# A change to a kernel

A Trainium2 kernel in raw Bass. Each change is traced through the code before it is run; then its result is given, and at the end why.

## The inputs

From the reference program:

~~~python
D_MODEL = 1024
BATCH = 1
SEQ = 512
DEPTH = 1
D_BRANCH = 512
N_BRANCHES = 3
EPS = 1e-6
GMLP_CHUNK = 128
GMLP_GROUPS = 4
GMLP_GDIM = D_BRANCH // GMLP_GROUPS
GLA_HEADS = 4
GLA_DK = D_BRANCH // 2 // GLA_HEADS
GLA_DV = D_BRANCH // GLA_HEADS
GLA_GATE_RANK = 16
GLA_GATE_TAU = 16.0
GLA_CHUNK = 64
DSA_HEADS = 4
DSA_HDIM = D_BRANCH // DSA_HEADS
DSA_IDX_HEADS = 4
DSA_IDX_DIM = 64
DSA_QBLOCK = 128
DSA_TOPK_MAX = 256
N_BUCKETS = 32
MAX_DISTANCE = 128
N_GROUPS = 4
EXPERTS_PER_GROUP = 4
N_EXPERTS = N_GROUPS * EXPERTS_PER_GROUP
D_EXPERT = 256
TOPK_IN_GROUP = 2
IN_SIZES = (
    D_BRANCH, D_BRANCH,
    GLA_HEADS * GLA_DK, GLA_HEADS * GLA_DK,
    GLA_HEADS * GLA_DV, GLA_HEADS * GLA_DV,
    GLA_GATE_RANK,
    DSA_HEADS * DSA_HDIM, DSA_HEADS * DSA_HDIM, DSA_HEADS * DSA_HDIM,
    DSA_IDX_HEADS * DSA_IDX_DIM, DSA_IDX_DIM, DSA_IDX_HEADS,
    N_BRANCHES * D_MODEL,
)
N_IN = sum(IN_SIZES)
N_META = 16
BLOCK_Q = 128
META_PAD = BLOCK_Q - N_META
def setup_inputs(seed=0):
    out = dict(first_inputs(seed))
    for name, value in second_inputs(seed + 1).items():
        if name != "x":
            out[name + "_2"] = value
    return out
def setup_inputs(seed=0):
    import zlib
    import numpy as np
    out = dict(_drawn_inputs(seed))
    spreads = {}
    factors = {'gmlp_ln_g': 4.503,
     'gmlp_ln_b': 22.964,
     'gmlp_b_s': 2.959,
     'gla_b_gate': 6.052,
     'gla_norm_g': 3.163,
     'dsa_qnorm_g': 8.0,
     'dsa_knorm_g': 8.0,
     'b_branch_gate': 4.775,
     'b_group': 51.369,
     'b_router': 44.499,
     'b_forget_2': 4.888,
     'g_ffn2_post_2': 3.684,
     'rel_bias': 4.629}
    for name, (base, spread) in spreads.items():
        noise = np.random.default_rng([zlib.crc32(name.encode()), seed]).standard_normal(out[name].shape)
        drawn = base * np.exp(spread * noise) if base else spread * noise
        out[name] = __import__('jax').numpy.asarray(drawn.astype(out[name].dtype))
    for name, factor in factors.items():
        out[name] = (out[name] * factor).astype(out[name].dtype)
    return out
~~~

## The kernel

This version passes the check below. Parts that the changes do not touch are left out, as marked.

~~~python
from contextlib import ExitStack
import numpy as np
import concourse.bass as bass
from concourse import mybir
F32 = mybir.dt.float32
F32R = mybir.dt.float32r
ALU = mybir.AluOpType
ACT = mybir.ActivationFunctionType
AX = mybir.AxisListType.X
P = 128
D = 1024
SQ_OWN = 3
KT = D // P
SEQ = 512
META = 16
TALL = SEQ + META
# ... lines 17 to 20 left out
RING = 3
CH = 2048
SLOTS = 4
TOPK = 128
# ... lines 25 to 33 left out
CHUNK = 64
SUB = 16
D_FF = 2816
FF_UNITS = D_FF // 256
# ... lines 38 to 59 left out
        self.eng, self.ready, self.free = eng, ready, free
        self.g = 0
        self.more = 0
    def claim(self):
        if self.g >= SLOTS:
            self.eng.wait_ge(self.free[self.g % SLOTS], self.g // SLOTS + self.more)
        return self.g % SLOTS
    def made(self, ins):
        ins.then_inc(self.ready[self.g % SLOTS], 1)
        self.g += 1
    def arrive(self):
        self.eng.wait_ge(self.ready[self.g % SLOTS], self.g // SLOTS + 1 + self.more)
        return self.g % SLOTS
    def release(self, ins):
        ins.then_inc(self.free[self.g % SLOTS], 1)
        self.g += 1
    def skip(self, n=1):
        self.g += n
    def wait_released(self, g):
        self.eng.wait_ge(self.free[g % SLOTS], g // SLOTS + 1 + self.more)
# ... lines 80 to 83 left out
        self.eng, self.sem, self.n, self.more = eng, sem, 0, 0
    def mark(self, ins):
        self.n += 1
        ins.then_inc(self.sem, 1)
        return self.n
    def wait(self, n=None):
        self.eng.wait_ge(self.sem, (self.n if n is None else n) + self.more)
# ... lines 91 to 97 left out
def build(nc, a, one_hot, out):
    with ExitStack() as ctx:
        BASE = 1280
        names = {}
        def at(name, off, shape, dt=F32):
            names[name] = off
            return nc.alloc_sbuf_tensor_at(name, [P] + list(shape), dt, offset=off)
        def sem(name):
            return ctx.enter_context(nc.semaphore(name))
        PS = ctx.enter_context(nc.psum_tensor("PS", [P, SLOTS, 2, 512], F32))
        B = BASE
        w_raw = at("w_raw", B, [RING, CH])
        w_lo = at("w_lo", B, [RING, CH], F32R); B += RING * CH * 4
        w_hi = at("w_hi", B, [RING, CH], F32R); B += RING * CH * 4
        R = at("R", B, [KT, TALL]); B += KT * TALL * 4
        HF_OFF = B
        Hf = at("Hf", B, [KT, TALL]); B += KT * TALL * 4
        HH_AT = B
        HH = at("HH", B, [KT, TALL], F32R); B += KT * TALL * 4
        HL_AT = B
        HL = at("HL", B, [KT, TALL], F32R); B += KT * TALL * 4
# ... lines 119 to 151 left out
        def ar(name, off, shape, dt=F32):
            assert off + int(np.prod(shape)) * 4 <= room, (name, off, room)
            return at(name, A0 + off, shape, dt)
        def hf(name, off, shape, dt=F32):
            assert off + int(np.prod(shape)) * 4 <= 3 * KT * TALL * 4
            return at(name, HF_OFF + off, shape, dt)
# ... lines 158 to 219 left out
        mod_late = ar("mod_late", 86016, [2, KT, 256])
# ... lines 221 to 228 stand in the diff
        permT = ar("permT", 40960, [NTOK, SEQ], F32R)
        ysort = ar("ysort", 0, [NTOK, D])
        XSH = hf("XSH", 0, [NTOK, KT, P], F32R)
        XSL = hf("XSL", 16384, [NTOK, KT, P], F32R)
# ... lines 233 to 250 left out
        for x, off in enumerate([BASE + 16384 * q for q in range(3)] + [A0 + 81920, A0 + 49152, A0 + 16384]):
# ... lines 252 to 278 left out
        free = [sem(f"psum_free{s}") for s in range(SLOTS)]
        w_in_sem = [sem(f"chunk_landed{s}") for s in range(RING)]
        hi_done = sem("chunk_hi_done")
        split = sem("chunk_split")
# ... lines 283 to 306 left out
        hraw_ready = sem("h_ready")
        hh_ready = sem("h_hi_ready")
        hl_ready = sem("h_lo_ready")
        act_link = sem("act_link")
        dve_link = sem("dve_link")
# ... lines 312 to 335 left out
        yh_ready = sem("y_hi_ready")
# ... lines 337 to 342 stand in the diff
        tmh_ready = sem("h2_rows_hi_ready")
# ... lines 344 to 376 left out
        n_p1, n_m1, n_wo = len(P1), 18, 4
        n_ff, n_p2, n_m2 = 3 * FF_UNITS, 12, 12
# ... lines 379 to 381 left out
        KQV = [c0 for _, c0 in P2[:6]]
        FORGET_AT, FOX_FROM = 1, 3
        FOX = [(m, i) for m in range(4) for i in range(NTOK)]
# ... lines 385 to 390 stand in the diff
            if n < MOD1:
# ... lines 392 to 394 left out
        def _(sp):
            count = [0, 0]
            def load(src, shape_k, n, more=0):
                c = count[0]
                if c >= RING:
                    sp.wait_ge(begun, c - RING + 2 + more)
                dst = w_raw[:, c % RING, :].rearrange("p (k n) -> p k n", k=shape_k)
                sp.dma_start(dst, src).then_inc(w_in_sem[c % RING], 16)
# ... lines 403 to 405 left out
            def load_mod(n):
# ... lines 407 to 410 left out
                dst, landed, _ = mod_slot(n)
                sp.dma_start(dst, wk("w_mod")[:, :, 256 * n:256 * n + 256]).then_inc(landed, 16)
# ... lines 413 to 463 left out
            def swiglu_loads(gate, up, down, units):
                load(gate(0), KT, 256)
                load(up(0), KT, 256)
                c0 = count[0]
# ... lines 468 to 529 left out
        def _(pool):
# ... lines 531 to 542 left out
            pool.affine_select(out=tri[:, :], in_=ones[:, :], compare_op=ALU.is_ge, fill=0.0, base=0,
                               pattern=[[1, P]], channel_multiplier=-1).then_inc(consts, 1)
            pool.affine_select(out=outside[:, :], in_=outside[:, :], compare_op=ALU.is_ge, fill=OUTSIDE, base=0,
                               pattern=[[-1, P]], channel_multiplier=1).then_inc(consts, 1)
# ... lines 547 to 552 stand in the diff
            for c in range(1, RING):
                split_chunk(c, c)
            rounds = (BEFORE_MOE - RING) // RING
            assert RING * (rounds + 1) == BEFORE_MOE
            with pool.Fori(0, rounds) as i:
                for s in range(RING):
                    split_chunk(RING + s, s, i)
            pool.wait_ge(area_free, 1)
            pool.iota(iota[:, :], pattern=[[1, SEQ]], base=0, channel_multiplier=0,
# ... lines 562 to 573 stand in the diff
            mm = nc.tensor.matmul
            cur = {"c": 0, "more": 0}
            def begin_chunk():
                c = cur["c"]
                pe.wait_ge(split, c + 1 + cur["more"])
                cur["c"] += 1
                cur["fresh"] = True
                return c % RING
            def product(o, l, r, **k):
                ins = mm(o, l, r, **k)
                if cur["fresh"]:
                    ins.then_inc(begun, 1)
                    cur["fresh"] = False
                return ins
# ... lines 588 to 594 left out
            def fm_chunk(nk, mt, rh, rl_, T, after=None):
                s_w = begin_chunk()
                hi = w_hi[:, s_w, :].rearrange("p (k n) -> p k n", k=nk)
                lo = w_lo[:, s_w, :].rearrange("p (k n) -> p k n", k=nk)
                for m in range(mt):
                    s = W.claim()
                    for k in range(nk):
                        cs = slice(P * m, P * m + P)
                        if cur["h"] is not None and m == 0:
                            pe.wait_ge(hl_ready, cur["h"] + k + 1)
                        ins = three(outs_of(s, T), (hi[:, k, cs], lo[:, k, cs]), (rh(k), rl_(k)), k == 0, k == nk - 1)
                    W.made(ins)
                    if after is not None:
                        after(m)
                cur["h"] = None
            def h_operands(t0_, T):
                return (lambda k: HH[:, k, t0_:t0_ + T]), (lambda k: HL[:, k, t0_:t0_ + T])
            def tm_chunk(tiles, after=None):
                s_w = begin_chunk()
                hi = w_hi[:, s_w, :].rearrange("p (k n) -> p k n", k=KT)
                lo = w_lo[:, s_w, :].rearrange("p (k n) -> p k n", k=KT)
                for t, (t_0, tn) in enumerate(tiles):
                    s = W.claim()
                    for k in range(KT):
                        for n, (l, r) in enumerate(((HH, hi), (HH, lo), (HL, hi))):
                            ins = product(PS[0:tn, s, 0, 0:256], l[:, k, t_0:t_0 + tn], r[:, k, :],
                                          start=k == 0 and n == 0, stop=k == KT - 1 and n == 2)
# ... lines 622 to 627 stand in the diff
                G, J = token_groups(T)
# ... lines 629 to 634 left out
            def sum_squares(T, sq, last=KT - 1):
                G, J = token_groups(T)
                s = W.claim()
                for k in range(last + 1):
                    if k == last and last < KT - 1:
                        hcount["sum"] += 1
                        pe.wait_ge(sqsum_ready, hcount["sum"])
                    else:
                        pe.wait_ge(sq_ready, hcount["sq"] + k + 1)
# ... lines 644 to 648 left out
            def spread_root(T):
                hcount["rs"] += 1
                pe.wait_ge(rs_ready, hcount["rs"])
                spread_rms(0, T)
            def norm(T):
                sum_squares(T, Hf, SQ_OWN)
                spread_root(T)
            def await_h(now=True):
                if now:
                    pe.wait_ge(hl_ready, hcount["hl"] + KT)
                else:
                    cur["h"] = hcount["hl"]
                hcount["hl"] += KT
# ... lines 662 to 1016 left out
            def gate_up_half(u, half):
# ... lines 1018 to 1027 left out
                hi = m_hi[x][:, :].rearrange("p (g k f) -> p g k f", g=2, k=4)
                lo = m_lo[x][:, :].rearrange("p (g k f) -> p g k f", g=2, k=4)
# ... lines 1030 to 1042 left out
            def down(u):
                x = chunk_c(u) % M_SLOTS
                blk, ee = u // N_GRP, u % N_GRP
                pe.wait_ge(m_landed[x], 32 * (chunk_c(u) // M_SLOTS + 1))
                pe.wait_ge(at_ready, u + 1)
                if ee == 0 and blk >= 2:
                    pe.wait_ge(y_added, blk - 1)
                w = m_raw[x][:, :].rearrange("p (k n) -> p k n", k=2)
                for k in range(2):
                    for b in range(2):
                        ins = mm(PS[:, 2 + blk % 2, b, :], m_aT[:, k, :], w[:, k, 512 * b:512 * b + 512],
                                 start=ee == 0 and k == 0, stop=ee == N_GRP - 1 and k == 1)
                ins.then_inc(m_used, 1)
# ... lines 1056 to 1066 left out
            for m in range(KT):
                s = W.claim()
                for j in range(NTOK):
                    for n, ys in enumerate((YSH[:, j, :], YSL[j][:, :])):
                        ins = mm(PS[:, s, 0, :], ys[:, P * m:P * m + P], permT[:, j, :],
# ... lines 1072 to 1105 stand in the diff
            tok5 = [(META + P * t, P) for t in range(NTOK)] + [(0, META)]
            full, real = h_operands(0, TALL), h_operands(META, SEQ)
            def fox_logits(m, i):
# ... lines 1109 to 1131 left out
                last = []
                for e in range(2):
                    for cs in cols:
                        c0 = max(cs.start, d0)
# ... lines 1136 to 1141 left out
            def fox_transposes(x):
                m, i = FOX[x]
                pe.wait_ge(pn2_ready, x + 1)
                for part in range(1 if i < NTOK - 1 else 2):
                    s = W.claim()
                    for e in range(2) if i < NTOK - 1 else (part,):
                        src = pr2[:, x % 3, e, :]
# ... lines 1149 to 1151 left out
                        b, c0 = (e, P * (i + 1)) if i < NTOK - 1 else (1, 0)
# ... lines 1153 to 1185 left out
            for n_p, (kind, c0) in enumerate(P2):
# ... lines 1187 to 1202 left out
                else:
                    fm_chunk(KT, 2, *full, TALL, after)
            while at_step["n"] < len(FOX) + 4:
                fox_step()
            merge(2, YH2, YL2, META)
# ... lines 1208 to 1215 stand in the diff
                for half in range(2):
# ... lines 1217 to 1221 left out
            assert cur["c"] == NCHUNK
        @block.scalar
        def _(act):
# ... lines 1225 to 1231 stand in the diff
                return ap if T <= 512 else ap.rearrange("p (b n) -> p b n", b=2)
            def evac(out_, func=ACT.Copy, src=None, **k):
# ... lines 1234 to 1239 left out
            def norm(T, src, shift=None, split=True, tiles=True):
                for k in range(KT):
                    if tiles:
                        W.wait_released(W.g - KT + k)
                    else:
                        n_["r"] += 1
                        act.wait_ge(r_ready, n_["r"])
# ... lines 1247 to 1254 stand in the diff
                        n_["hraw"] += 1
                        act.wait_ge(hraw_ready, n_["hraw"])
# ... lines 1257 to 1260 left out
                    af(HH[:, k, 0:T], Hf[:, k, 0:T], ACT.Copy).then_inc(hh_ready, 1)
            hi = {"c": 0, "rounds": 0}
            def next_hi():
                c = hi["c"]
# ... lines 1265 to 1274 stand in the diff
            for t in range(NTOK):
                L.mark(af(sq_scratch[:, t, :], x_tok[:, t, :], ACT.Square, accum_out=ssq[:, t:t + 1]))
            L.wait()
            af(rsc[:, 0:NTOK], ssq[:, :], ACT.Sqrt, scale=1.0 / D, bias=eps[:, 0:1]).then_inc(root_ready, 1)
            act.wait_ge(cols_ready, 1)
            af(c_act[:, :], C1[:, V1["c"]:V1["c"] + KT], ACT.Silu).then_inc(cact_ready, 1)
            real = lambda k: R[:, k, META:TALL]
            every = lambda k: R[:, k, 0:TALL]
# ... lines 1283 to 1292 left out
            for k in range(KT):
                h, gain, shift = Hf[:, k, 0:SEQ], gain1[:, k:k + 1], modc[:, k:k + 1]
                if k % 2:
                    L(af(h, h, ACT.Identity, bias=shift, scale=gain))
                    af(HH[:, k, 0:SEQ], h, ACT.Copy).then_inc(hh_ready, 1)
                else:
                    af(HH[:, k, 0:SEQ], h, ACT.Identity, bias=shift, scale=gain).then_inc(hh_ready, 1)
# ... lines 1300 to 1302 left out
            af(w_small_hi[:, :, :], w_small[:, :, :], ACT.Copy).then_inc(small_hi, 1)
# ... lines 1304 to 1324 left out
            def gla_out(h):
                evac(og[:, h, :].rearrange("p (c b t) -> p b c t", b=2, t=CHUNK),
                     src=lambda s: PS[:, s, :, 0:SEQ // 2].rearrange("p b (c t) -> p b c t", t=CHUNK))
# ... lines 1328 to 1564 left out
            for t in range(NTOK):
# ... lines 1566 to 1569 left out
                af(TMH[:, t, :, :].rearrange("p k (m a) -> p m a k", a=16),
                   PS[:, s, :, :].rearrange("p b (m a k) -> p (b m) a k", a=16, k=KT), ACT.Copy).then_inc(tmh_ready, 1)
# ... lines 1572 to 1574 left out
            for k in range(KT):
# ... lines 1576 to 1579 left out
                act.sem_inc(xs_hi, 1)
# ... lines 1581 to 1586 left out
            def block_hi(blk):
                j = act.value_load(sched[0:1, 0, blk:blk + 1], min_val=0, max_val=NTOK - 1)
                af(XBH[:, blk % 2, :, :].rearrange("p k n -> p (k n)"),
                   XSH[:, bass.ds(j, 1), :, :].rearrange("p j k n -> p (j k n)"), ACT.Copy).then_inc(xb_hi, 1)
# ... lines 1591 to 1594 left out
            def silu_of(u):
                act.wait_ge(m_used, chunk_b(u) + 1)
                af(m_sg[:, :], PS[:, 0, u % 2, 0:256], ACT.Silu).then_inc(sg_ready, 1)
            def act_rows(u):
# ... lines 1599 to 1601 left out
                af(m_aT[:, :, :].rearrange("p k n -> p (k n)"), PS[:, 1, u % 2, 0:256], ACT.Copy).then_inc(at_ready, 1)
# ... lines 1603 to 1606 left out
            for n in range(UNITS):
# ... lines 1608 to 1616 left out
                if n % N_GRP == 0 and n // N_GRP >= N_GRP:
                    sorted_y = n // N_GRP - N_GRP
                    act.wait_ge(y_added, sorted_y + N_GRP)
                    af(YSH[:, sorted_y, :], ysort[:, sorted_y, :], ACT.Copy).then_inc(ysh_ready, 1)
            act.wait_ge(y_added, BLOCKS)
            af(YSH[:, NTOK - 1, :], ysort[:, NTOK - 1, :], ACT.Copy).then_inc(ysh_ready, 1)
# ... lines 1623 to 1659 stand in the diff
            def forget():
# ... lines 1661 to 1667 left out
            def fox_exp(x):
# ... lines 1669 to 1671 left out
                for e in range(2):
                    if e == 0 or i == NTOK - 1:
                        s = W.arrive()
                    src = PS[:, s, e, 0:n_all] if i < NTOK - 1 else PS[:, s, :, :].rearrange("p b n -> p (b n)")[:, 0:n_all]
# ... lines 1676 to 1741 left out
            for _ in range(4):
# ... lines 1743 to 1750 stand in the diff
                    s = W.arrive()
                    ins = af(o_tok[:, t, 512 * half:512 * half + 512], ps(s), ACT.Copy)
                    W.release(ins)
                    W.wait_released(W.g - 1)
                    act.sem_inc(o_ready, 1)
        @block.vector
        def _(dve):
            W = PsumWalk(dve, ready, free)
# ... lines 1759 to 1765 stand in the diff
                return ap if T <= 512 else ap.rearrange("p (b n) -> p b n", b=2)
            def h_lo(T):
                for k in range(KT):
# ... lines 1769 to 1774 stand in the diff
                    dve.wait_ge(sq_ready, n_["sq"] + k + 1)
                    ins = tt(total, total, sq[:, k, 0:T], ALU.add)
# ... lines 1777 to 1781 left out
            def norm(T, src, gain, post=None, split=True):
                G, J = token_groups(T)
                add_squares(Hf, T)
                W.wait_released(W.g)
                W.skip()
                v_.reciprocal(rsc[0:G, 0:J], rsc[0:G, 0:J]).then_inc(rs_ready, 1)
                apply_rms(T, src, gain, post, split)
            def apply_rms(T, src, gain, post=None, split=True):
                s = W.arrive()
                for k in range(KT):
# ... lines 1792 to 1794 left out
                    elif post is None:
                        ins.then_inc(hraw_ready, 1)
                    else:
                        L.mark(ins)
                if post is not None:
                    L.wait()
                    W.wait_released(W.g - 1)
                    for k in range(KT):
# ... lines 1803 to 1808 stand in the diff
                n = n_["mod"]
                n_["mod"] += 1
# ... lines 1811 to 1819 left out
                stt(o, raw[:, KT - 1, :], c_act[:, KT - 1:KT], o, ALU.mult, ALU.add).then_inc(macc_ready, 1)
                if n >= MOD1:
                    dve.wait_ge(macc_ready, d + 1)
                    dve.sem_inc(mod_used, 1)
# ... lines 1824 to 1832 left out
            dve.sem_inc(cols_ready, 1)
# ... lines 1834 to 1848 left out
            def mod_sum(n):
                d = mod_dve(n)
                dve.wait_ge(mod_scaled, n - 1)
                v_.tensor_reduce(macc[:, d % 2, :].unsqueeze(2), mod_early[n][:, :, :].rearrange("p k n -> p n k"), AX, ALU.add).then_inc(
# ... lines 1853 to 1879 left out
            def scores(x0):
                for x in range(x0, x0 + 4):
# ... lines 1882 to 1885 left out
                    src = relu_s[:, x % 2, 0:w]
# ... lines 1887 to 1891 left out
            rounds = [(i, r) for i in (1, 2, 3) for r in range(TOPK // 8)]
# ... lines 1893 to 1960 left out
            HEADS = [(dq, eps[:, 2:3]), (dk, C1[:, kn:kn + 1]), (og, C1[:, gn:gn + 1])]
# ... lines 1962 to 2338 left out
            blocks = []
# ... lines 2340 to 2347 left out
            L.wait()
# ... lines 2349 to 2361 left out
            def add_block(blk):
                dve.wait_ge(m_used, chunk_c(N_GRP * blk + N_GRP - 1) + 1)
                y = ysort[:, bass.ds(blocks[blk], 1), :].rearrange("p j n -> p (j n)")
                tt(y, y, PS[:, 2 + blk % 2, :, :].rearrange("p b n -> p (b n)"), ALU.add).then_inc(y_added, 1)
            def sorted_lo(j):
                dve.wait_ge(ysh_ready, j + 1)
                tt(YSL[j][:, :], ysort[:, j, :], YSH[:, j, :].bitcast(F32), ALU.subtract).then_inc(ysl_ready, 1)
# ... lines 2369 to 2387 left out
            sorted_lo(NTOK - 1)
# ... lines 2389 to 2435 stand in the diff
            def c2(n):
                return lambda k: C2[:, 8 * n + k:8 * n + k + 1]
            L.mark(ts(gain1[:, :], C2[:, 8:16], 0.5, None, ALU.mult))
            L.mark(ts(gain2[:, :], C2[:, 40:48], 0.5, None, ALU.mult))
# ... lines 2440 to 2447 stand in the diff
            L.mark(ts(selF[:, :], ones[:, 0:8], 0.0, None, ALU.mult))
            L.mark(v_.tensor_copy(identR[:, :], ident[:, :]))
            L.mark(v_.tensor_copy(outR[:, :], outside[:, :]))
            L.wait()
            for b in range(4):
                L.mark(v_.tensor_copy(selF[32 * b:32 * b + 8, :], ident[32 * b:32 * b + 8, 32 * b:32 * b + 8]))
            L.wait()
            def forget_sums():
# ... lines 2456 to 2464 left out
                dve.sem_inc(negF_ready, 1)
# ... lines 2466 to 2547 left out
            merge([ya2[:, k, :] for k in range(4)] + [pc[:, k, META:TALL] for k in range(4)], YH2, YL2, sg2, mt2, 2)
# ... lines 2549 to 2559 stand in the diff
_INS = ["x", "c", "w_mod", "b_mod", "g_norm1", "g_norm2", "w_in", "gmlp_ln_g", "gmlp_ln_b", "gmlp_w_s", "gmlp_b_s",
# ... lines 2561 to 2582 left out
~~~

## The check

Each version is built for the chip and then run in the instruction-level simulator with its race detector on. The run must end, and the outputs must be finite and agree with the reference within bounds. A version can fail by a data race, a semaphore race, a deadlock, NaN or inf, wrong values, a read of memory that it has not written, or a refusal by the build. The simulator fills memory that was never written with NaN and refuses most reads of bytes that still belong to an earlier tile.

## Change 1, to the kernel above

~~~diff
--- before.py
+++ after.py
@@ -221,8 +221,20 @@
         yacc = ar("yacc", 0, [KT, TALL])
         ah = ar("ah", 16896, [2, 2, TALL], F32R)
         al = ar("al", 25344, [2, 2, TALL], F32R)
-        actf = ar("actf", 33792, [2, TALL])
-        sg = ar("sg", 38016, [2, TALL])
+        sg = hf("sg", 0, [2, TALL])
+        actf = hf("actf", 4224, [2, TALL])
+        fu = hf("fu", 8448, [TALL // 2])
+        fx = hf("fx", 9504, [TALL // 2])
+        fp = hf("fp", 10560, [TALL // 2])
+        HHx = ar("HHx", 33792, [3, 4, TALL // 2], F32R)
+        HLx = ar("HLx", 46464, [3, 4, TALL // 2], F32R)
+        HXr = ar("HXr", 46464, [3, 4, TALL // 2])
+        HLr = at("HLr", HL_AT, [KT, TALL])
+        wx_raw, wx_lo, wx_hi = [], [], []
+        for x, off in enumerate((77824, 90112, 65536)):
+            wx_raw.append(ar(f"wx_raw{x}", off, [3, 4, P]))
+            wx_lo.append(ar(f"wx_lo{x}", off, [3, 4, P], F32R))
+            wx_hi.append(ar(f"wx_hi{x}", off + 6144, [3, 4, P], F32R))
         TMH = ar("TMH", 0, [NTOK, KT, P], F32R)
         TML = ar("TML", 16384, [NTOK, KT, P], F32R)
         perm = ar("perm", 32768, [NTOK, SEQ], F32R)
@@ -337,6 +349,18 @@
         yl_ready = sem("y_lo_ready")
         merged_ready = sem("merged_ready")
         moe_act = sem("swiglu_act_ready")
+        wn_ready = sem("chunk_block_sum_in_place_ready")
+        wx_ready = sem("chunk_extra_blocks_ready")
+        hix_done = sem("chunk_extra_hi_done")
+        splitx = sem("chunk_extra_split")
+        hp_ready = sem("h_block_lo_by_pool_ready")
+        t_ready = sem("h_block_sums_ready")
+        t3_ready = sem("h_block_difference_ready")
+        fp_ready = sem("first_block_product_copied")
+        gate_sum = sem("gate_blocks_summed")
+        gate_silu = sem("gate_silu_done")
+        actf_ready = sem("swiglu_product_ready")
+        ah_ready = sem("swiglu_product_hi_ready")
         area_free = sem("projection_tiles_taken")
         h2_ready = sem("h2_tile_ready")
         iota_ready = sem("iota_ready")
@@ -385,6 +409,18 @@
         NCHUNK = n_p1 + n_m1 + n_wo + n_ff + n_p2 + n_m2 + n_wo + n_ff
         BEFORE_MOE = n_p1 + n_m1 + n_wo
         block = ctx.enter_context(nc.Block())
+        FF_AT = (BEFORE_MOE, BEFORE_MOE + n_ff + n_p2 + n_m2 + n_wo)
+        HH_AT_FF = (2 * KT, 4 * KT + 12)
+        def seven(c):
+            for b in FF_AT:
+                if 0 <= c - b < n_ff - 1:
+                    return c - b < 2 or (c - b - 2) % 3 < 2
+            return False
+        def seven_made(c):
+            return sum(seven(x) for x in range(c))
+        def weight_blocks(w):
+            w = w.rearrange("p (k n) -> p k n", k=KT)
+            return w[:, 0:4, 0:P], w[:, 4:8, 0:P], w[:, 0:4, P:2 * P], w[:, 4:8, P:2 * P]
         def mod_dve(n):
             return n - sum(m < n for m in MOD_PE)
         def mod_slot(n):
@@ -547,6 +583,30 @@
             def split_chunk(c, s, more=0):
                 pool.wait_ge(hi_done, c + 1 + more * RING)
                 pool.tensor_tensor(w_lo[:, s, :], w_raw[:, s, :], w_hi[:, s, :].bitcast(F32), ALU.subtract).then_inc(split, 1)
+            def split_seven(c, s, more=0):
+                split_chunk(c, s, more)
+                pool.wait_ge(hix_done, seven_made(c) + 1 + more * 2)
+                pool.tensor_tensor(wx_lo[s][:, :, :, :], wx_raw[s][:, :, :, :], wx_hi[s][:, :, :, :].bitcast(F32),
+                                   ALU.subtract).then_inc(splitx, 1)
+            def h_blocks(n, T):
+                H, base = T // 2, HH_AT_FF[n]
+                pool.wait_ge(hh_ready, base + KT)
+                pool.tensor_tensor(HL[:, 4:8, 0:H], Hf[:, 4:8, 0:H], HH[:, 4:8, 0:H].bitcast(F32), ALU.subtract).then_inc(hp_ready, 1)
+                pool.tensor_tensor(HXr[:, 1, :, 0:H], Hf[:, 4:8, H:T], Hf[:, 0:4, H:T], ALU.subtract).then_inc(t3_ready, 1)
+                pool.wait_ge(hh_ready, base + KT + 3)
+                pool.wait_ge(t3_ready, n + 1)
+                pool.tensor_tensor(HLx[:, 1, :, 0:H], HXr[:, 1, :, 0:H], HHx[:, 1, :, 0:H].bitcast(F32), ALU.subtract).then_inc(hp_ready, 1)
+                pool.tensor_tensor(HL[:, 4:8, H:T], Hf[:, 4:8, H:T], HH[:, 4:8, H:T].bitcast(F32), ALU.subtract).then_inc(hp_ready, 1)
+            def swiglu_splits(n, T):
+                c = FF_AT[n]
+                split_seven(c, c % RING)
+                split_seven(c + 1, (c + 1) % RING)
+                h_blocks(n, T)
+                with pool.Fori(0, FF_UNITS - 1) as i:
+                    split_seven(c + 2, (c + 2) % RING, i)
+                    split_seven(c + 3, (c + 3) % RING, i)
+                    split_chunk(c + 4, (c + 4) % RING, i)
+                split_chunk(c + n_ff - 1, (c + n_ff - 1) % RING)
             split_chunk(0, 0)
             pool.wait_ge(small_hi, 1)
             pool.tensor_tensor(w_small_lo[:, :, :], w_small[:, :, :], w_small_hi[:, :, :].bitcast(F32), ALU.subtract).then_inc(small_split, 1)
@@ -562,12 +622,15 @@
                       allow_small_or_imprecise_dtypes=True).then_inc(iota_ready, 1)
             pool.affine_select(out=triS[:, :], in_=ones[:, :], compare_op=ALU.is_ge, fill=0.0, base=-1,
                                pattern=[[1, P]], channel_multiplier=-1).then_inc(iota_ready, 1)
-            rounds = (NCHUNK - BEFORE_MOE) // RING
+            swiglu_splits(0, TALL)
+            mixer_at = FF_AT[0] + n_ff
+            rounds = (FF_AT[1] - mixer_at) // RING
             with pool.Fori(0, rounds) as i:
                 for s in range(RING):
-                    split_chunk(BEFORE_MOE + s, s, i)
-            for c in range(BEFORE_MOE + RING * rounds, NCHUNK):
+                    split_chunk(mixer_at + s, (mixer_at + s) % RING, i)
+            for c in range(mixer_at + RING * rounds, FF_AT[1]):
                 split_chunk(c, c % RING)
+            swiglu_splits(1, SEQ)
         @block.tensor
         def _(pe):
             W = PsumWalk(pe, ready, free)
@@ -622,6 +685,33 @@
                     W.made(ins)
                     if after is not None:
                         after(t)
+            xcount = {"n": 0, "more": 0}
+            def seven_products(T, h_from=None):
+                s_w = begin_chunk()
+                H = T // 2
+                w_n = [weight_blocks(w[:, s_w, :]) for w in (w_hi, w_lo)]
+                w_x = [w[s_w] for w in (wx_hi, wx_lo)]
+                h_n, h_x = (HH, HL), (HHx, HLx)
+                left = [[w[0], w[1], w[2], x[:, 0], x[:, 1], w[3], x[:, 2]] for w, x in zip(w_n, w_x)]
+                right = [[h[:, 0:4, 0:H], h[:, 4:8, 0:H], h[:, 0:4, H:T], x[:, 0, :, 0:H], x[:, 1, :, 0:H], x[:, 2, :, 0:H],
+                          h[:, 4:8, H:T]] for h, x in zip(h_n, h_x)]
+                for n in range(7):
+                    if n == 3:
+                        pe.wait_ge(splitx, xcount["n"] + 1 + xcount["more"])
+                        xcount["n"] += 1
+                    if n % 2 == 0:
+                        s = W.claim()
+                    if h_from is not None:
+                        if n in (1, 4, 6):
+                            pe.wait_ge(hp_ready, h_from[1] + (1, 4, 6).index(n) + 1)
+                        else:
+                            pe.wait_ge(hl_ready, h_from[0] + (0, 2, 3, 5).index(n) + 1)
+                    for k in range(4):
+                        for x, (l, r) in enumerate(((0, 0), (0, 1), (1, 0))):
+                            ins = product(PS[:, s, n % 2, 0:H], left[l][n][:, k, :], right[r][n][:, k, :],
+                                          start=k == 0 and x == 0, stop=k == 3 and x == 2)
+                    if n % 2 == 1 or n == 6:
+                        W.made(ins)
             hcount = {"sq": 0, "sum": 0, "hl": 0, "hsq": 0, "mod": 0, "rs": 0}
             cur["h"] = None
             def spread_rms(c0, T):
@@ -1072,34 +1162,33 @@
                                  start=j == 0 and n == 0, stop=j == NTOK - 1 and n == 1)
                 W.made(ins)
             units_done = {"n": 0}
-            def swiglu(units, T, t0_):
-                rh_, rl_ = h_operands(t0_, T)
+            def swiglu(n, units, T):
                 base = units_done["n"]
-                def up():
-                    fm_chunk(KT, 2, rh_, rl_, T)
-                    fm_chunk(KT, 2, rh_, rl_, T)
+                def up(h_from=None):
+                    seven_products(T, h_from)
+                    seven_products(T)
                 def down(n, par, more=0):
                     pe.wait_ge(moe_act, base + n + 1 + more)
                     fm_chunk(2, KT, lambda k: ah[:, par, k, 0:T], lambda k: al[:, par, k, 0:T], T)
-                up()
-                c0, g0 = cur["c"], W.g
+                up((hcount["hl"], 3 * n))
+                hcount["hl"] += 4
+                c0, g0, x0 = cur["c"], W.g, xcount["n"]
                 pairs = (units - 1) // 2
                 with pe.Fori(0, pairs) as i:
-                    cur["c"], W.g = c0, g0
-                    cur["more"], W.more = i * 6, i * 6
+                    cur["c"], W.g, xcount["n"] = c0, g0, x0
+                    cur["more"], W.more, xcount["more"] = i * 6, i * 8, i * 4
                     for par in range(2):
                         up()
                         down(par, par, i * 2)
-                cur["c"], W.g = c0 + 6 * pairs, g0 + 24 * pairs
-                cur["more"], W.more = 0, 0
+                cur["c"], W.g, xcount["n"] = c0 + 6 * pairs, g0 + 32 * pairs, x0 + 4 * pairs
+                cur["more"], W.more, xcount["more"] = 0, 0, 0
                 for n in range(2 * pairs, units):
                     if n + 1 < units:
                         up()
                     down(n, n % 2)
                 units_done["n"] += units
             norm(TALL)
-            await_h(now=False)
-            swiglu(FF_UNITS, TALL, 0)
+            swiglu(0, FF_UNITS, TALL)
             norm(TALL)
             norm(TALL)
             await_h(now=False)
@@ -1208,8 +1297,7 @@
             out_projection()
             norm(SEQ)
             norm(SEQ)
-            await_h(now=False)
-            swiglu(FF_UNITS, SEQ, 0)
+            swiglu(1, FF_UNITS, SEQ)
             norm(SEQ)
             pe.wait_ge(r_done, 1)
             for t in range(NTOK):
@@ -1225,7 +1313,7 @@
             W = PsumWalk(act, ready, free)
             L = Link(act, act_link)
             af = nc.scalar.activation
-            n_ = {"r": 0, "hraw": 0, "hh": 0, "hn": 0, "lg": 0, "ysrc": 0, "merged": 0, "std": 0}
+            n_ = {"r": 0, "hraw": 0, "hh": 0, "hn": 0, "lg": 0, "ysrc": 0, "merged": 0, "std": 0, "t": 0, "t3": 0, "ff": 0}
             def ps(s, T=SEQ):
                 return PS[:, s, 0, 0:T] if T <= 512 else PS[:, s, 0:2, 0:T // 2]
             def sv(ap, T):
@@ -1247,8 +1335,30 @@
                     af(Hf[:, k, 0:T], src(k), ACT.Square).then_inc(sq_ready, 1)
                 root(T)
                 W.skip(1)
-                if split:
+                if split == "blocks":
+                    split_blocks(T)
+                elif split:
                     shift_and_split(T, shift)
+            def split_blocks(T):
+                H = T // 2
+                for k in range(KT):
+                    if k < KT - 1:
+                        n_["hraw"] += 1
+                        act.wait_ge(hraw_ready, n_["hraw"])
+                    else:
+                        W.wait_released(W.g - 1)
+                    w = H if k < 4 else T
+                    af(HH[:, k, 0:w], Hf[:, k, 0:w], ACT.Copy).then_inc(hh_ready, 1)
+                act.wait_ge(t_ready, n_["t"] + 1)
+                af(HH[:, 0:4, H:T], HLr[:, 0:4, H:T], ACT.Copy).then_inc(hh_ready, 1)
+                act.wait_ge(t_ready, n_["t"] + 2)
+                af(HHx[:, 0, :, 0:H], HXr[:, 0, :, 0:H], ACT.Copy).then_inc(hh_ready, 1)
+                act.wait_ge(t3_ready, n_["t3"] + 1)
+                af(HHx[:, 1, :, 0:H], HXr[:, 1, :, 0:H], ACT.Copy).then_inc(hh_ready, 1)
+                act.wait_ge(t_ready, n_["t"] + 3)
+                af(HHx[:, 2, :, 0:H], HXr[:, 2, :, 0:H], ACT.Copy).then_inc(hh_ready, 1)
+                n_["t"] += 3
+                n_["t3"] += 1
             def shift_and_split(T, shift=None):
                 for k in range(KT):
                     if k < KT - 1:
@@ -1265,10 +1375,16 @@
                 if c >= NCHUNK:
                     return
                 rounds = hi["rounds"]
-                act.wait_ge(w_in_sem[c % RING], 16 * (c // RING + 1) + rounds * 16)
+                if seven(c):
+                    act.wait_ge(wn_ready, seven_made(c) + 1 + rounds * 2)
+                else:
+                    act.wait_ge(w_in_sem[c % RING], 16 * (c // RING + 1) + rounds * 16)
                 if c >= RING:
                     act.wait_ge(begun, c - 1 + rounds * RING)
                 af(w_hi[:, c % RING, :], w_raw[:, c % RING, :], ACT.Copy).then_inc(hi_done, 1)
+                if seven(c):
+                    act.wait_ge(wx_ready, seven_made(c) + 1 + rounds * 2)
+                    af(wx_hi[c % RING][:, :, :, :], wx_raw[c % RING][:, :, :, :], ACT.Copy).then_inc(hix_done, 1)
                 hi["c"] += 1
             act.wait_ge(x_in, 16)
             act.wait_ge(consts, CONSTS)
@@ -1623,37 +1739,45 @@
             for _ in range(2):
                 next_hi()
             W.skip(KT)
-            def swiglu(units, T, last=False):
-                def gates(waits):
-                    b = W.g
+            def swiglu(units, T):
+                base = n_["ff"]
+                def silu(n):
+                    act.wait_ge(gate_sum, base + n + 1)
+                    af(sg[:, :, 0:T], sg[:, :, 0:T], ACT.Silu).then_inc(gate_silu, 1)
+                def product_hi(n, par):
+                    act.wait_ge(actf_ready, base + n + 1)
+                    af(ah[:, par, :, 0:T], actf[:, :, 0:T], ACT.Copy).then_inc(ah_ready, 1)
+                def first_product():
+                    s = W.arrive()
+                    af(fp[:, 0:T // 2], PS[:, s, 0, 0:T // 2], ACT.Copy).then_inc(fp_ready, 1)
+                    W.skip(4)
+                def unit(n, par):
+                    first_product()
                     next_hi()
-                    for m in range(2):
-                        if waits:
-                            W.wait_released(b - 10 + m)
-                        s = W.arrive()
-                        W.release(af(sv(sg[:, m, 0:T], T), ps(s, T), ACT.Silu))
+                    silu(n)
+                    first_product()
                     next_hi()
-                    W.skip(2)
-                gates(False)
-                g0, c0 = W.g, hi["c"]
-                W.wait_released(g0 - 2)
-                W.wait_released(g0 - 1)
-                pairs = (units - 1) // 2 - last
+                    product_hi(n, par)
+                unit(0, 0)
+                c0, g0 = hi["c"], W.g
+                pairs = (units - 1) // 2 - 1
                 with act.Fori(0, pairs) as i:
-                    W.g, W.more = g0, i * 6
                     hi["c"], hi["rounds"] = c0, i * 2
-                    for _ in range(2):
-                        gates(True)
+                    W.g, W.more = g0, i * 8
+                    for par in (1, 0):
+                        unit(i * 2 + (2 - par), par)
                         next_hi()
                         W.skip(KT)
-                W.g, W.more = g0 + 24 * pairs, 0
                 hi["c"], hi["rounds"] = c0 + 6 * pairs, 0
-                for n in range(2 * pairs, units):
-                    if n + 1 < units:
-                        gates(True)
+                W.g, W.more = g0 + 32 * pairs, 0
+                for n in range(2 * pairs + 1, units):
+                    unit(n, n % 2)
                     next_hi()
                     W.skip(KT)
-            norm(TALL, every)
+                next_hi()
+                W.skip(KT)
+                n_["ff"] += units
+            norm(TALL, every, split="blocks")
             swiglu(FF_UNITS, TALL)
             norm(TALL, lambda k: yacc[:, k, 0:TALL], split=False)
             norm(TALL, every, tiles=False)
@@ -1743,8 +1867,8 @@
                 next_hi()
             W.skip(8)
             norm(SEQ, y_real, split=False)
-            norm(SEQ, real, tiles=False)
-            swiglu(FF_UNITS, SEQ, last=True)
+            norm(SEQ, real, tiles=False, split="blocks")
+            swiglu(FF_UNITS, SEQ)
             norm(SEQ, y_real, split=False)
             for t in range(NTOK):
                 for half in range(2):
@@ -1759,7 +1883,7 @@
             L = Link(dve, dve_link)
             v_ = nc.vector
             tt, ts, stt = v_.tensor_tensor, v_.tensor_scalar, v_.scalar_tensor_tensor
-            n_ = {"r": 0, "hh": 0, "mod": 0, "hn": 0, "sq": 0, "p": 0, "y": 0}
+            n_ = {"r": 0, "hh": 0, "mod": 0, "hn": 0, "sq": 0, "p": 0, "y": 0, "fp": 0, "rounds": 0}
             def ps(s, T=SEQ):
                 return PS[:, s, 0, 0:T] if T <= 512 else PS[:, s, 0:2, 0:T // 2]
             def sv(ap, T):
@@ -1769,6 +1893,38 @@
                     n_["hh"] += 1
                     dve.wait_ge(hh_ready, n_["hh"])
                     tt(HL[:, k, 0:T], Hf[:, k, 0:T], HH[:, k, 0:T].bitcast(F32), ALU.subtract).then_inc(hl_ready, 1)
+            def h_blocks(T):
+                H, base = T // 2, n_["hh"]
+                assert base in HH_AT_FF
+                def lo(dst, src, hi_):
+                    tt(dst, src, hi_.bitcast(F32), ALU.subtract).then_inc(hl_ready, 1)
+                dve.wait_ge(hh_ready, base + 4)
+                lo(HL[:, 0:4, 0:H], Hf[:, 0:4, 0:H], HH[:, 0:4, 0:H])
+                n_t = 3 * HH_AT_FF.index(base)
+                tt(HLr[:, 0:4, H:T], Hf[:, 0:4, H:T], Hf[:, 0:4, 0:H], ALU.subtract).then_inc(t_ready, 1)
+                dve.wait_ge(hh_ready, base + KT)
+                dve.wait_ge(t_ready, n_t + 1)
+                tt(HXr[:, 0, :, 0:H], Hf[:, 4:8, H:T], HLr[:, 0:4, H:T], ALU.subtract).then_inc(t_ready, 1)
+                dve.wait_ge(hh_ready, base + KT + 1)
+                lo(HL[:, 0:4, H:T], HLr[:, 0:4, H:T], HH[:, 0:4, H:T])
+                dve.wait_ge(t_ready, n_t + 2)
+                tt(HXr[:, 2, :, 0:H], HXr[:, 0, :, 0:H], Hf[:, 4:8, 0:H], ALU.subtract).then_inc(t_ready, 1)
+                dve.wait_ge(hh_ready, base + KT + 2)
+                lo(HLx[:, 0, :, 0:H], HXr[:, 0, :, 0:H], HHx[:, 0, :, 0:H])
+                dve.wait_ge(hh_ready, base + KT + 4)
+                lo(HLx[:, 2, :, 0:H], HXr[:, 2, :, 0:H], HHx[:, 2, :, 0:H])
+                n_["hh"] += KT + 4
+            def weight_sums(c):
+                more, s = n_["rounds"], c % RING
+                n = seven_made(c) + 1
+                dve.wait_ge(w_in_sem[s], 16 * (c // RING + 1) + more * 16)
+                a11, a12, a21, a22 = weight_blocks(w_raw[:, s, :])
+                x = wx_raw[s]
+                tt(x[:, 1], a11, a21, ALU.subtract)
+                tt(a21, a21, a22, ALU.add).then_inc(wn_ready, 1)
+                dve.wait_ge(wn_ready, n + more * 2)
+                L(tt(x[:, 0], a21, a11, ALU.subtract))
+                tt(x[:, 2], a12, x[:, 0], ALU.subtract).then_inc(wx_ready, 1)
             def add_squares(sq, T):
                 total = sq[:, SQ_OWN, 0:T]
                 for k in range(SQ_OWN + 1, KT):
@@ -1803,6 +1959,8 @@
                         n_["r"] += 1
                         tt(post(k), post(k), Hf[:, k, 0:T], ALU.add).then_inc(r_ready, 1)
                     dve.wait_ge(r_ready, n_["r"])
+                elif split == "blocks":
+                    h_blocks(T)
                 elif split:
                     h_lo(T)
             def mod_products():
@@ -2389,47 +2547,79 @@
             for m in range(KT):
                 s = W.arrive()
                 W.release(stt(R[:, m, META:TALL], ps(s), modc[:, 40 + m:41 + m], R[:, m, META:TALL], ALU.mult, ALU.add))
+                if m in (4, 6):
+                    weight_sums(FF_AT[0] + m // 2 - 2)
             for b in range(1, 5):
                 W.wait_released(W.g - b)
             units_done = {"n": 0}
-            def swiglu(units, T):
+            def swiglu(f, units, T):
+                H = T // 2
+                at_ = FF_AT[f]
+                base = units_done["n"]
+                weight_sums(at_ + 2)
                 for k in range(KT):
                     L.mark(v_.memset(yacc[:, k, 0:T], 0.0))
                 L.wait()
-                base = units_done["n"]
-                def up(n, par, more=0):
-                    W.skip(2)
-                    for m in range(2):
-                        s = W.arrive()
-                        W.wait_released(W.g - 2)
-                        f = actf[:, m, 0:T]
-                        W.release(tt(sv(f, T), ps(s, T), sv(sg[:, m, 0:T], T), ALU.mult))
-                        W.wait_released(W.g - 1)
-                        L(v_.tensor_copy(ah[:, par, m, 0:T], f))
-                        ins = tt(al[:, par, m, 0:T], f, ah[:, par, m, 0:T].bitcast(F32), ALU.subtract)
-                        if m == 1:
-                            ins.then_inc(moe_act, 1)
-                def down():
+                def block_sums(dst):
+                    s0 = W.arrive()
+                    n_["fp"] += 1
+                    dve.wait_ge(fp_ready, n_["fp"] + n_["rounds"] * 2)
+                    tt(dst[:, 0, 0:H], fp[:, 0:H], PS[:, s0, 1, 0:H], ALU.add)
+                    W.skip(1)
+                    s1 = W.arrive()
+                    u_ = L.mark(tt(fu[:, 0:H], fp[:, 0:H], PS[:, s1, 1, 0:H], ALU.add))
+                    L.wait(u_)
+                    w_ = L.mark(tt(dst[:, 0, H:T], fu[:, 0:H], PS[:, s1, 0, 0:H], ALU.add))
+                    dve.sem_inc(free[s0], 1)
+                    W.skip(1)
+                    s2 = W.arrive()
+                    x_ = L.mark(tt(fx[:, 0:H], fu[:, 0:H], PS[:, s2, 0, 0:H], ALU.add))
+                    L.wait(x_)
+                    tt(dst[:, 1, H:T], fx[:, 0:H], PS[:, s1, 0, 0:H], ALU.add).then_inc(free[s1], 1)
+                    tt(dst[:, 1, 0:H], fx[:, 0:H], PS[:, s2, 1, 0:H], ALU.subtract).then_inc(free[s2], 1)
+                    W.skip(1)
+                    s3 = W.arrive()
+                    W.release(tt(dst[:, 0, H:T], dst[:, 0, H:T], PS[:, s3, 0, 0:H], ALU.add))
+                    W.wait_released(W.g - 1)
+                def gates():
+                    block_sums(sg)
+                    dve.sem_inc(gate_sum, 1)
+                def ups(n, par, more=0):
+                    block_sums(actf)
+                    dve.wait_ge(gate_silu, base + n + 1)
+                    tt(actf[:, :, 0:T], actf[:, :, 0:T], sg[:, :, 0:T], ALU.mult).then_inc(actf_ready, 1)
+                    dve.wait_ge(ah_ready, base + n + 1)
+                    tt(al[:, par, :, 0:T], actf[:, :, 0:T], ah[:, par, :, 0:T].bitcast(F32), ALU.subtract).then_inc(moe_act, 1)
+                def down(then=None):
                     for m in range(KT):
                         s = W.arrive()
                         y = sv(yacc[:, m, 0:T], T)
                         W.release(tt(y, y, ps(s, T), ALU.add))
-                up(0, 0)
-                pairs = (units - 1) // 2
-                g0, l0 = W.g, L.n
-                per = 4
+                        if m == 3 and then is not None:
+                            weight_sums(then)
+                gates()
+                weight_sums(at_ + 3)
+                ups(0, 0)
+                pairs = (units - 1) // 2 - 1
+                g0, l0, f0 = W.g, L.n, n_["fp"]
+                def unit(n, c, par):
+                    gates()
+                    if c is not None:
+                        weight_sums(c)
+                    ups(n, par)
+                    down(None if c is None else c + 1)
                 with dve.Fori(0, pairs) as i:
                     W.g, L.n = g0, l0
-                    W.more, L.more = i * 6, i * per
-                    for par in range(2):
-                        up(i * 2 + (par + 1), 1 - par, i * 2)
-                        down()
-                W.g, L.n = g0 + 24 * pairs, l0 + per * pairs
-                W.more = L.more = 0
-                for n in range(2 * pairs, units):
-                    if n + 1 < units:
-                        up(n + 1, (n + 1) % 2)
-                    down()
+                    W.more, L.more, n_["rounds"] = i * 8, i * 16, i * 2
+                    unit(i * 2 + 1, at_ + 5, 1)
+                    unit(i * 2 + 2, at_ + 8, 0)
+                assert L.n - l0 == 16, L.n - l0
+                W.g, L.n, n_["fp"] = g0 + 32 * pairs, l0 + 16 * pairs, f0 + 4 * pairs
+                W.more = L.more = n_["rounds"] = 0
+                for n in range(2 * pairs + 1, units):
+                    c = at_ + 3 * n + 2
+                    unit(n, c if n + 1 < units else None, n % 2)
+                down()
                 units_done["n"] += units
                 for b in range(1, 5):
                     W.wait_released(W.g - b)
@@ -2440,8 +2630,8 @@
             L.wait()
             every = lambda k: R[:, k, 0:TALL]
             real = lambda k: R[:, k, META:TALL]
-            norm(TALL, every, c2(0))
-            swiglu(FF_UNITS, TALL)
+            norm(TALL, every, c2(0), split="blocks")
+            swiglu(0, FF_UNITS, TALL)
             norm(TALL, lambda k: yacc[:, k, 0:TALL], lambda k: gain1[:, k:k + 1], post=every)
             norm(TALL, every, c2(2))
             L.mark(ts(FS[:, :], ones[:, 0:1].to_broadcast([P, TALL]), 0.0, None, ALU.mult))
@@ -2549,11 +2739,13 @@
             for m in range(KT):
                 s = W.arrive()
                 W.release(v_.tensor_copy(yacc[:, m, 0:SEQ], ps(s)))
+                if m in (4, 6):
+                    weight_sums(FF_AT[1] + m // 2 - 2)
             for b in range(1, 5):
                 W.wait_released(W.g - b)
             norm(SEQ, lambda k: yacc[:, k, 0:SEQ], c2(3), post=real)
-            norm(SEQ, real, c2(4))
-            swiglu(FF_UNITS, SEQ)
+            norm(SEQ, real, c2(4), split="blocks")
+            swiglu(1, FF_UNITS, SEQ)
             norm(SEQ, lambda k: yacc[:, k, 0:SEQ], lambda k: gain2[:, k:k + 1], post=real)
             dve.sem_inc(r_done, 1)
 _OUT = (1, SEQ, D)
~~~

### Trace

1. The hunks in order.
 - The first moves `sg` and `actf` into the `Hf` region, adds `fu`, `fx`, `fp` there, and adds `HHx`, `HLx`/`HXr`, `HLr` and three `wx_*` sets in the area.
 - The second adds twelve semaphores.
 - The third adds `FF_AT`, `HH_AT_FF`, `seven`, `seven_made` and `weight_blocks`.
 - The Pool hunks add `split_seven`, `h_blocks` and `swiglu_splits`, and re-cut the split loops.
 - The PE hunks add `seven_products`, which puts seven block products in four PSUM slots, and rewrite the counts in `swiglu`.
 - The Scalar hunks add `split_blocks`, the extra `wx_hi` copy in `next_hi`, and a new `swiglu`.
 - The Vector hunks add `h_blocks`, `weight_sums` and `block_sums`, and re-time the loop.

2. Do the PSUM counts agree? PE makes 4 slots for the gate, 4 for up and 8 for down, 16 per unit and 32 per pair. With `SLOTS` = 4, `W.more` = `i * 8` is right. In `block_sums` the Vector walk does skip, skip, skip, release, which is 4. Scalar arrives once and skips 4. Each slot gets one `free` increment: `sem_inc(free[s0])`, `then_inc(free[s1])`, `then_inc(free[s2])`, and the release of s3. The counts agree.

3. Is `free[s0]` raised too early? It follows `L.wait(u_)`. `u_` is a later Vector instruction than the read of `PS[:, s0, 1]`, and Scalar's read of bank 0 of that slot is covered by `fp_ready`. Closed.

4. The Link count. `block_sums` marks 3 times, so gate plus up give 6, and two `weight_sums` give 2 more if `L(...)` marks once. That is 8 per unit and 16 per pair, matching `assert L.n - l0 == 16`. The body of `L(...)` is left out.

5. The loop offsets. A pair of units takes 6 chunks, so the ring position repeats and each slot gains 2 loads. Four of the six are seven-product chunks, which gives `xcount["more"] = i * 4`. On Pool one trip is 3 chunks with two extra sets, so `more * RING` and `more * 2` hold.

6. The algebra. The operand blocks are x[0] = a21+a22-a11, x[1] = a11-a21, x[2] = a12-x[0]. On the h side they are t1 = h12-h11, t2 = h22-t1, t3 = h22-h12 and t4 = t2-h21. The products are P1 = a11·h11, P2 = a12'·h21, (a21+a22)·t1, x0·t2, x1·t3, x2·h22 and a22·t4. In `left`, indices 0 to 6 are w0, w1, w2, x0, x1, w3, x2, where the split order of `weight_blocks` is a11 (k low, columns low), a12 as named (k high, columns low), a21 (k low, columns high), a22. In `weight_sums` `a11, a12, a21, a22` take the same order, and the left operand is transposed by the matmul, so the names fit the Winograd form. The combination is U = P1+x0·t2, then + (a21+a22)·t1 and + x2·h22 for output block 12. `fx` = U+x1·t3 gives blocks 21 and 22. Values close.

7. Are weight bytes overwritten too soon? `w_raw` and `w_lo` are both placed at `B` before it advances, so they are the same bytes. In `weight_sums` the third and fourth operations are `L(tt(x[:, 0], a21, a11, ...))` and `tt(x[:, 2], a12, x[:, 0], ...).then_inc(wx_ready, 1)`. Both read `w_raw[:, s, :]` after `wn_ready` has been raised.

8. What does `wn_ready` release? Scalar's `next_hi` waits `wn_ready`, copies `w_raw` to `w_hi` and raises `hi_done`. Only after that does it wait `wx_ready`. On Pool, `split_seven` begins with `split_chunk`, which waits only `hi_done` and then writes all of `w_lo[:, s, :]`, including the bytes of a11, a12 and a21.

9. Trace chunk `FF_AT[0]`, slot 0. Vector's a21+a22 ends and `wn_ready` = 1. Scalar copies 2048 elements and `hi_done` rises. Pool writes `w_lo[:, 0, :]`. Vector's read of a11 for x[0] and of a12 for x[2] is ordered before `wx_ready`, which Pool meets only through `hix_done`, after this write. Does `begun` or `w_in_sem` order the two? Both precede the sums. No printed edge runs from those reads to Pool's write, so nothing orders a write after two reads on another engine. The Scalar copy is usually longer than the two short Vector operations, so the values may survive, but the pair is unordered at every seven-product chunk.

10. Does the placement over `Hf` hold? A row of `Hf` is 528 elements. `fp` is element 2640, `Hf[:, 5, 0:264]`. Scalar waits `t_ready` +3, and PE's n = 1 waits Pool's first subtraction, so `fp` is ordered. `fu` is element 2112, `Hf[:, 4, 0:264]`, covered in the same way. `sg` and `actf` cover rows 0 to 3, whose Pool reader is covered by `t3_ready`.

11. `fx` is element 2376, which is `Hf[:, 4, 264:528]`. Pool's last step in `h_blocks` reads `Hf[:, 4:8, H:T]` for `HL[:, 4:8, H:T]` and raises the third `hp_ready`. PE waits that third count only at n = 6. Vector writes `fx` after `W.arrive()` on s2, which is n = 4 and 5; n = 4 waits only the second `hp_ready`, and n = 5 waits `hl_ready`. So the `fx` write also has no order after Pool's read. For T = 512 the read is columns 256 to 511 and the overlap remains.

12. Do the `wx` buffers recycle safely? `wx_raw` shares bytes with `wx_lo`. The load of chunk c waits `begun` at c-1, so chunk c-3 has ended on PE before the sums rewrite the slot. That closes. Whether MoE buffers around area offset 81920 are idle at the first `weight_sums` depends on lines left out.

13. Is there a hang? Scalar's unit waits `gate_sum`, Vector's `ups` waits `gate_silu` and `ah_ready`, and Scalar raises `fp_ready` for the up chunk before it waits `actf_ready`. The sums for the next chunk come before Scalar's matching `next_hi`. No cycle appears.

14. Weighing: counts, algebra and slot recycling hold. The first fault met is Pool's `w_lo` write against Vector's reads of the same `w_raw` bytes, present on every schedule as a missing edge. The `fx` write over `Hf[:, 4, H:T]` is a second. A race detector that judges by ordering should report the first at the opening SwiGLU chunk, so the forecast is a data race.

Verdict before the run: it fails with a data race (chance of passing: 12 in 100).

### Result

The version failed with a data race.

~~~text
RaceCondition: Single-core race (core 0)
WRITE(w_lo_50) without proper synchronization with prior op READ(w_raw_49) which is DVE instruction #807, but this WRITE is only synchronized with DVE instructions through #806.
Prior Instruction I-14086 : DVE TensorTensor wait:S[chunk_block_sum_in_place_ready]>=1 out=[dt.float32@wx_raw0_179_set:[[1536, 128], [1, 512]]] in=[dt.float32@w_raw_49_set+128:[[6144, 128], [256, 4], [1, 128]], dt.float32@w_raw_49_set:[[6144, 128], [256, 4], [1, 128]]] op=AluOpType.subtract  update:S[dve_link]++1
Current Instruction I-1202 :  PL TensorTensor wait:S[chunk_hi_done]>=40 out=[dt.float32r@w_lo_50_set:[[6144, 128], [1, 2048]]] in=[dt.float32@w_raw_49_set:[[6144, 128], [1, 2048]], dt.float32@w_hi_51_set:[[6144, 128], [1, 2048]]] op=AluOpType.subtract  update:S[chunk_split]++1
~~~

## Trying a fix

Steps 8 and 9 found it: DVE #807 reads `w_raw_49`, Pool's I-1202 overwrites it as `w_lo_50` after `chunk_hi_done`>=40, covering only #806. Pool must wait `hix_done` first, which follows `wx_ready`. Step 11's `fx` overlap is also cured, by moving `fx` to `Hf` row 6.

~~~diff
--- before.py
+++ after.py
@@ -225,5 +225,5 @@
         actf = hf("actf", 4224, [2, TALL])
         fu = hf("fu", 8448, [TALL // 2])
-        fx = hf("fx", 9504, [TALL // 2])
+        fx = hf("fx", 12672, [TALL // 2])
         fp = hf("fp", 10560, [TALL // 2])
         HHx = ar("HHx", 33792, [3, 4, TALL // 2], F32R)
@@ -585,6 +585,6 @@
                 pool.tensor_tensor(w_lo[:, s, :], w_raw[:, s, :], w_hi[:, s, :].bitcast(F32), ALU.subtract).then_inc(split, 1)
             def split_seven(c, s, more=0):
+                pool.wait_ge(hix_done, seven_made(c) + 1 + more * 2)
                 split_chunk(c, s, more)
-                pool.wait_ge(hix_done, seven_made(c) + 1 + more * 2)
                 pool.tensor_tensor(wx_lo[s][:, :, :, :], wx_raw[s][:, :, :, :], wx_hi[s][:, :, :, :].bitcast(F32),
                                    ALU.subtract).then_inc(splitx, 1)
~~~

`hix_done` follows Scalar's wait on `wx_ready`, raised by Vector's last read of the chunk, so both reads precede the `w_lo` write. That wait needs no product of the same chunk, so no cycle is added. At byte 12672 `fx` meets only the first-half columns of row 6, whose Pool read ends before the first `hp_ready`. Counts stay unchanged. The risk is a hidden fault in area overlaps or left-out lines. Chance of passing: 66 in 100.

The patched version passed the check.

The pass confirms that ordering the reads before Pool's write removes the reported race; the patched version was not run on a chip. The race is cured, with more order than needed. "Pool must wait `hix_done` first" is too strong: `wx_ready` would do, and the patch gives up overlap of Scalar's `wx_hi` copy with Pool's `w_lo` write. No run tested the `fx` move alone, so it rests on the printed offsets. No further place shows.

## Why change 1 failed

A write must be synchronised with every earlier read of its bytes on another engine, as the message states, and a semaphore covers only what precedes its increment. Before the change Vector took no sums from `w_raw`: besides Pool's own subtraction, Scalar's copy read the chunk, and `hi_done` came after it. Plain chunks still need no more.

On a chip the edge is missing too, because the Trainium skill's architecture page has the engines run in parallel, ordered only by semaphores. By its formulas the Scalar copy takes about 1.9 µs and two 512-element Vector operations about 1.4 µs. The margin is thin, and the SBUF page lets a Pool operation block a two-input Vector one, so corrupted sums are possible (not run).

The trace in hindsight. The forecast was right. Steps 7 to 9 decided it, naming the operation, the semaphore that fires too early and the Pool write. Step 1 misplaces one name: `HLr` is not in the area but at `HL_AT`, over the bytes of `HL`. The forecast does not rest on this. The message's `update:S[dve_link]++1` on the `x[:, 0]` operation supports step 4's assumption, made over left-out lines, that `L(...)` marks once. Step 11's second fault recounts from the printed offsets and waits, though no run reported it. The patched version lacks it, since byte 12672 puts `fx` on row 6 from column 0, where Pool's read precedes the first `hp_ready`. The pass agrees with the no-hang finding of step 13 and leaves no simulator objection to the area offsets that step 12 left open.

To carry over. When a semaphore is raised after an in-place update while later instructions of the same helper still read that buffer, follow that semaphore through every engine to the first overwrite, including one made under an aliased name such as `w_lo` over `w_raw`. When scratch is laid over a buffer, check that the last reader on each engine comes before the first scratch write.
